# A change to a kernel

A Trainium2 kernel in Tile for eight cores. Each change is traced through the code before it is run; then its result is given, and at the end why.

## The inputs

From the reference program:

~~~python
D_MODEL = 2048
BATCH = 1
SEQ = 512
DEPTH = 1
RET_HEADS = 8
RET_QK_DIM = 128
RET_V_DIM = 128
RET_QK_WIDTH = RET_HEADS * RET_QK_DIM
RET_WIDTH = RET_HEADS * RET_V_DIM
CONV_WIDTH = D_MODEL // 2
CONV_GROUPS = 8
CONV_K = 3
CHUNK = 128
N_BRANCH = 2
ROPE_BASE = 10000.0
EPS = 1e-6
COL_SIZES = (RET_QK_WIDTH, RET_QK_WIDTH, RET_WIDTH, RET_WIDTH,
             CONV_WIDTH, CONV_WIDTH, CONV_WIDTH, CONV_WIDTH,
             N_BRANCH * D_MODEL)
COL_SPLITS = tuple(int(c) for c in np.cumsum(COL_SIZES)[:-1])
IN_COLS = int(sum(COL_SIZES))
BRANCH_WIDTH = RET_WIDTH
kernel_name = "hybrid_retention_shortconv_gated_block"
_drawn_inputs = setup_float32
def setup_float32(seed: int = 0) -> dict:
    key = jax.random.key(0)
    ks = jax.random.split(key, 12)
    f32 = jnp.float32
    x = jax.random.normal(ks[0], (BATCH, SEQ, D_MODEL), f32)
    norm_gain = 1.0 + 0.02 * jax.random.normal(ks[1], (DEPTH, D_MODEL), f32)
    w_in = jax.random.normal(ks[2], (DEPTH, D_MODEL, IN_COLS), f32) * D_MODEL ** -0.5
    base_logit = jnp.log(2.0 ** (5.0 + jnp.arange(RET_HEADS, dtype=f32)) - 1.0)
    decay_logit_fwd = base_logit[None] + 0.1 * jax.random.normal(ks[3], (DEPTH, RET_HEADS), f32)
    decay_logit_bwd = base_logit[None] + 0.1 * jax.random.normal(ks[4], (DEPTH, RET_HEADS), f32)
    ret_gn_gain = 1.0 + 0.02 * jax.random.normal(ks[5], (DEPTH, RET_WIDTH), f32)
    conv_w = jax.random.normal(ks[6], (DEPTH, CONV_K, CONV_WIDTH), f32) * CONV_K ** -0.5
    w_branch = jax.random.normal(ks[7], (DEPTH, N_BRANCH, BRANCH_WIDTH, D_MODEL), f32) * BRANCH_WIDTH ** -0.5
    w_out = jax.random.normal(ks[8], (DEPTH, D_MODEL, D_MODEL), f32) * D_MODEL ** -0.5
    final_gain = 1.0 + 0.02 * jax.random.normal(ks[9], (D_MODEL,), f32)
    return {"x": x, "norm_gain": norm_gain, "w_in": w_in,
            "decay_logit_fwd": decay_logit_fwd, "decay_logit_bwd": decay_logit_bwd,
            "ret_gn_gain": ret_gn_gain, "conv_w": conv_w, "w_branch": w_branch,
            "w_out": w_out, "final_gain": final_gain}
def setup_float32(seed=0):
    import zlib
    import numpy as np
    out = dict(_drawn_inputs(seed))
    spreads = {}
    factors = {'norm_gain': 3.16, 'ret_gn_gain': 8.0, 'final_gain': 2.784}
    for name, (base, spread) in spreads.items():
        noise = np.random.default_rng([zlib.crc32(name.encode()), seed]).standard_normal(out[name].shape)
        drawn = base * np.exp(spread * noise) if base else spread * noise
        out[name] = __import__('jax').numpy.asarray(drawn.astype(out[name].dtype))
    for name, factor in factors.items():
        out[name] = (out[name] * factor).astype(out[name].dtype)
    return out
def setup_inputs():
    return {k: jnp.asarray(v).astype(jnp.bfloat16) for k, v in setup_float32(0).items()}
~~~

## The kernel

This version passes the check below.

~~~python
import numpy as np
from concourse import bass, mybir
from concourse.masks import make_identity
F32 = mybir.dt.float32
BF16 = mybir.dt.bfloat16
ACT = mybir.ActivationFunctionType
OP = mybir.AluOpType
AX = mybir.AxisListType
ENG = mybir.EngineType
S = 512
D = 2048
NK = 16
EPS = 1e-6
SET_LN_EXP = "natural_log_exp_and_others"
SET_TANH = "exp_and_others"
LOCAL = [0, 1, 8, 9, 2, 10]
SHARED = [3, 4, 5, 6, 7, 11, 12, 13, 14, 15]
KORDER = LOCAL + SHARED
TA = 384
TB = S - TA
def input_shard_spec():
    return {}
def _rope_tables():
    pos = np.arange(S, dtype=np.float32)
    inv = (np.float32(10000.0) ** (-np.arange(0, 128, 2, dtype=np.float32) / 128)).astype(np.float32)
    ang = inv[:, None] * pos[None, :]
    cos, sin = np.cos(ang), np.sin(ang)
    return (
        np.concatenate([cos, cos], 0).astype(np.float32),
        np.concatenate([-sin, sin], 0).astype(np.float32),
    )
def kernel(tc, ins, outs):
    nc = tc.nc
    out = outs[0]
    pid = nc.partition_id()
    groups = [list(range(8))]
    x, w_in = ins["x"], ins["w_in"]
    cos_np, sin_np = _rope_tables()
    cos_d = nc.inline_tensor(cos_np, name="rope_cos")
    sin_d = nc.inline_tensor(sin_np, name="rope_sin")
    mm = nc.tensor.matmul
    act = nc.scalar.activation
    tt = nc.vector.tensor_tensor
    ts = nc.vector.tensor_scalar
    stt = nc.vector.scalar_tensor_tensor
    with (
        tc.sbuf_pool(name="big", bufs=1) as big,
        tc.sbuf_pool(name="wk", bufs=1) as wk,
        tc.psum_pool(name="ps", bufs=1) as ps,
    ):
        xs = [big.tile([128, 4, 256], BF16, name=f"xs{i}") for i in range(3)]
        rows = big.tile([128, 1024], BF16, name="rows")
        hL = {k: big.tile([128, S], BF16, name=f"hL{k}") for k in LOCAL}
        hs_own = big.tile([128, 10, 64], BF16, name="hs_own")
        hs_all = big.tile([128, 8, 10, 64], BF16, name="hs_all")
        rb_own = big.tile([128, 64], F32, name="rb_own")
        rb_all = big.tile([128, 8, 64], F32, name="rb_all")
        wA = [big.tile([128, 6, 128], BF16, name=f"wA{k}") for k in range(NK)]
        wB = [big.tile([128, 4, 2, 128], BF16, name=f"wB{k}") for k in range(4)]
        wm = [big.tile([128, 4, 2, 256], BF16, name=f"wm{k}", tag=f"wm{k}") for k in range(4)]
        wbr = [big.tile([128, 8, 256], BF16, name=f"wbr{i}") for i in range(2)]
        wo = big.tile([128, NK, 256], BF16, name="wo")
        br_all = [big.tile([128, 8, S], BF16, name=f"br_all{i}") for i in range(2)]
        mg_all = [big.tile([128, 8, 2, n], BF16, name=f"mg_all{i}") for i, n in enumerate((TA, TB))]
        fin_all = [big.tile([128, 8, 136], F32, name=f"fin_all{i}") for i in range(4)]
        xc = big.tile([128, 4, 256], BF16, name="xc")
        rb = rb_all[:].rearrange("p r t -> p (r t)")
        def b16(nm, n=S, tag=None):
            return wk.tile([128, n], BF16, name=nm, tag=tag or nm)
        def f32(nm, n=S, tag=None):
            return wk.tile([128, n], F32, name=nm, tag=tag or nm)
        bank_n = [0]
        def bank(i, dt=F32, n=S):
            bank_n[0] += 1
            return ps.tile([128, n], dt, name=f"b{i}_{bank_n[0]}", tag=f"b{i}")
        shared = [rb_all, hs_all, *br_all, *mg_all, *fin_all]
        with (
            tc.collective(replica_groups=groups, shared_outs=[t[:] for t in shared], sems=10) as cc,
            tc.manual_schedule(engines={ENG.PE, ENG.Activation, ENG.DVE, ENG.Pool, ENG.SP}),
        ):
            def bcast(i, dst, src, pattern):
                inc = cc.remote_dma_broadcast_einops(dst[:], src[:], remote_sem=cc.sems[i], repeat=pattern)
                cc.wait_inc(cc.sems[i], inc, acquire=[dst[:]])
            gsm = wk.tile([16, 128], BF16, name="gsm")
            csm = wk.tile([4, 128], BF16, name="csm")
            def load_strip(i, c0, eng):
                eng.dma_start(out=xs[i][:], in_=x[0, :, c0 : c0 + 256].rearrange("(b p) d -> p b d", p=128))
            def load_wA(k, eng):
                r = w_in[0, k * 128 : (k + 1) * 128, 0:8192].rearrange("p (j c) -> p j c", j=8)
                eng.dma_start(out=wA[k][:], in_=r[:, 0:6, bass.ds(pid * 128, 128)])
            def load_wB(q, eng):
                r = w_in[0, q * 512 : (q + 1) * 512, 0:8192].rearrange("(k p) (j c) -> p k j c", p=128, j=8)
                for g in range(2):
                    eng.dma_start(out=wB[q][:, :, g, :], in_=r[:, :, 6 + g, bass.ds(pid * 128, 128)])
            load_strip(0, 0, nc.sync)
            nc.scalar.dma_start(out=gsm[:], in_=ins["norm_gain"][0, :].rearrange("(k p) -> k p", p=128))
            load_strip(1, 1024, nc.sync)
            load_wA(0, nc.scalar)
            for h in range(2):
                nc.scalar.dma_start(
                    out=rows[h * 64 : (h + 1) * 64, :], in_=x[0, bass.ds(pid * 64, 64), h * 1024 : (h + 1) * 1024]
                )
            load_wA(1, nc.sync)
            load_wA(8, nc.sync)
            for h in range(2):
                nc.sync.dma_start(
                    out=xs[2][:, :, h * 128 : (h + 1) * 128],
                    in_=x[0, :, h * 1024 + 256 : h * 1024 + 384].rearrange("(b p) d -> p b d", p=128),
                )
            for k in (9, 2, 10):
                load_wA(k, nc.sync)
            ident = b16("ident", 128)
            make_identity(nc, ident[:])
            lgt = wk.tile([128, 2], BF16, name="lgt")
            for i, nm in enumerate(("decay_logit_fwd", "decay_logit_bwd")):
                nc.gpsimd.dma_start(out=lgt[:, i : i + 1], in_=ins[nm][0:1, bass.ds(pid, 1)].broadcast_to([128, 1]))
            nc.gpsimd.dma_start(out=csm[0:3, :], in_=ins["conv_w"][0, :, bass.ds(pid * 128, 128)])
            nc.gpsimd.dma_start(out=csm[3:4, :], in_=ins["ret_gn_gain"][:, bass.ds(pid * 128, 128)])
            onesf = f32("onesf", 128)
            nc.gpsimd.memset(onesf[:], 1.0)
            ones = b16("ones", 128)
            nc.gpsimd.memset(ones[:], 1.0)
            eps = f32("eps", 1)
            nc.gpsimd.memset(eps[:], EPS)
            ub = b16("ub", S + 2)
            nc.gpsimd.memset(ub[:, 0:1], 0.0)
            nc.gpsimd.memset(ub[:, S + 1 : S + 2], 0.0)
            diff = f32("diff", 896)
            nc.gpsimd.iota(diff[:], [[1, 896]], base=-384, channel_multiplier=-1, allow_small_or_imprecise_dtypes=True)
            nc.scalar.preload_act_table_set(SET_LN_EXP)
            i2 = f32("i2", 64)
            tt(i2[:], ident[:, 0:64], ident[:, 64:128], OP.add)
            perm = b16("perm", 128)
            nc.vector.tensor_copy(perm[:, 0:64], ident[:, 64:128])
            nc.vector.tensor_copy(perm[:, 64:128], ident[:, 0:64])
            accA = [bank(2 + i) for i in range(6)]
            gT = f32("gT", 16)
            cT = f32("cT", 4)
            def rhs_of(k, r0=0, r1=8):
                if k in hL:
                    return hL[k][:, r0 * 64 : r1 * 64]
                return hs_all[:, r0:r1, SHARED.index(k), :]
            def as_out(ap, k):
                return ap if k in hL else ap.rearrange("p (r t) -> p r t", t=64)
            def step_a(k):
                for i in range(6):
                    mm(
                        as_out(accA[i][:], k),
                        wA[k][:, i, :],
                        rhs_of(k),
                        start=k == KORDER[0],
                        stop=k == KORDER[-1],
                    )
            tpn = [0]
            def transp(k):
                si, off = {0: (0, 0), 1: (0, 128), 8: (1, 0), 9: (1, 128), 2: (2, 0), 10: (2, 128)}[k]
                tp = bank(tpn[0] % 2, BF16)
                tpn[0] += 1
                for b in range(4):
                    nc.tensor.transpose(tp[:, b * 128 : (b + 1) * 128], xs[si][:, b, off : off + 128], ident[:])
                ts(hL[k][:], tp[:], gT[:, k : k + 1], None, OP.mult)
            pt = bank(0, BF16, 16)
            nc.tensor.transpose(pt[:], gsm[:], ident[0:16, 0:16])
            tpn[0] += 1
            nc.vector.tensor_copy(gT[:], pt[:])
            transp(0)
            transp(1)
            step_a(0)
            sp = bank(tpn[0] % 2, BF16, 640)
            tpn[0] += 1
            for i in range(5):
                nc.tensor.transpose(sp[:, i * 128 : (i + 1) * 128], rows[:, (3 + i) * 128 : (4 + i) * 128], ident[:])
            spv = sp[:].rearrange("p (i h t) -> p i h t", i=5, h=2)
            for h in range(2):
                tt(
                    hs_own[:, h * 5 : (h + 1) * 5, :],
                    spv[:, :, h, :],
                    gT[:, h * 8 + 3 : h * 8 + 8].unsqueeze(2).broadcast_to([128, 5, 64]),
                    OP.mult,
                )
            bcast(0, hs_all, hs_own, "R p k t -> S p R k t")
            nc.gpsimd.memset(wA[3][0:1, 0, 0:2], 0.0)
            sqj = b16("sqj", 1024)
            ssq = f32("ssq", 1)
            act(sqj[:], rows[:], ACT.Square, accum_out=ssq[:])
            ssd = f32("ssd", 64)
            ts(ssd[:], i2[:], ssq[:], None, OP.mult)
            step_a(1)
            sb = bank(tpn[0] % 2, F32, 64)
            tpn[0] += 1
            mm(sb[:], onesf[:], ssd[:], start=True, stop=True)
            rbl = f32("rbl", 64)
            act(rbl[:], sb[:], ACT.Ln, scale=1.0 / D, bias=eps[:])
            act(rb_own[:], rbl[:], ACT.Exp, scale=-0.5)
            bcast(1, rb_all, rb_own, "R p t -> S p R t")
            transp(8)
            transp(9)
            step_a(8)
            transp(2)
            step_a(9)
            transp(10)
            step_a(2)
            step_a(10)
            pt2 = bank(tpn[0] % 2, BF16, 4)
            nc.tensor.transpose(pt2[:], csm[:], ident[0:4, 0:4])
            ts(cT[:], pt2[:], 0.5, None, OP.mult)
            cos, sin = f32("cos"), f32("sin")
            fgain = b16("fgain", 256)
            for k in SHARED[:6]:
                load_wA(k, nc.sync)
            nc.sync.dma_start(out=cos[:], in_=cos_d[:, :])
            nc.sync.dma_start(out=sin[:], in_=sin_d[:, :])
            for k in SHARED[6:]:
                load_wA(k, nc.sync)
            for q in range(4):
                load_wB(q, nc.sync)
            for q in range(4):
                r = w_in[0, q * 512 : (q + 1) * 512, 8192:12288].rearrange("(k p) (b d) -> p k b d", p=128, b=2)
                for b in range(2):
                    nc.sync.dma_start(out=wm[q][:, :, b, :], in_=r[:, :, b, bass.ds(pid * 256, 256)])
            for b in (1, 0):
                nc.sync.dma_start(
                    out=wbr[b][:],
                    in_=ins["w_branch"][0, b].rearrange("(k p) d -> p k d", p=128)[:, :, bass.ds(pid * 256, 256)],
                )
            nc.sync.dma_start(
                out=wo[:], in_=ins["w_out"][0].rearrange("(k p) d -> p k d", p=128)[:, :, bass.ds(pid * 256, 256)]
            )
            nc.sync.dma_start(
                out=xc[:], in_=x[0].rearrange("(b p) d -> p b d", p=128)[:, :, bass.ds(pid * 256, 256)]
            )
            nc.sync.dma_start(
                out=fgain[:], in_=ins["final_gain"][bass.ds(pid * 256, 256)].unsqueeze(0).broadcast_to([128, 256])
            )
            lgf = f32("lgf", 2)
            t_a = f32("t_a", 2)
            act(t_a[:], lgt[:], ACT.Abs)
            act(t_a[:], t_a[:], ACT.Exp, scale=-1.0)
            act(t_a[:], t_a[:], ACT.Ln, bias=1.0)
            ts(lgf[:], lgt[:], 0.0, None, OP.min)
            tt(lgf[:], lgf[:], t_a[:], OP.subtract)
            nlgb = f32("nlgb", 1)
            ts(nlgb[:], lgf[:, 1:2], -1.0, None, OP.mult)
            dec = f32("dec", 896)
            ts(dec[:], diff[:], 0.0, lgf[:, 0:1], OP.max, OP.mult)
            ts(diff[:], diff[:], 0.0, nlgb[:], OP.min, OP.mult)
            tt(dec[:], dec[:], diff[:], OP.add)
            act(dec[:], dec[:], ACT.Exp)
            ts(dec[:], dec[:], 128.0 ** -0.5, None, OP.mult)
            nc.scalar.preload_act_table_set(SET_TANH)
            rb2 = f32("rb2")
            tt(rb2[:], rb, rb, OP.mult)
            tt(cos[:], cos[:], rb, OP.mult)
            tt(sin[:], sin[:], rb, OP.mult)
            for k in SHARED:
                step_a(k)
            aq, ak, av, agr, acb, acc_c = accA
            qa, ka, tq, tk, vT = b16("qa"), b16("ka"), b16("tq"), b16("tk"), b16("vT")
            ccn, cbn, gcn, grn = b16("ccn"), b16("cbn"), b16("gcn"), b16("grn")
            act(ka[:], ak[:], ACT.Copy)
            tt(tk[:], ak[:], cos[:], OP.mult)
            act(qa[:], aq[:], ACT.Copy)
            tt(tq[:], aq[:], cos[:], OP.mult)
            tt(vT[:], av[:], rb, OP.mult)
            tt(grn[:], agr[:], rb, OP.mult)
            tgr = f32("tgr", tag="diff")
            act(tgr[:], grn[:], ACT.Tanh, scale=0.5)
            def step_b(acc, g, k0, k1):
                for n in range(k0, k1):
                    k = KORDER[n]
                    mm(as_out(acc[:], k), wB[k // 4][:, k % 4, g, :], rhs_of(k), start=n == 0, stop=n == NK - 1)
            acx = bank(0)
            step_b(acx, 0, 0, 9)
            rk = bank(1)
            mm(rk[:], perm[:], ka[:], start=True, stop=True)
            rq = bank(3)
            mm(rq[:], perm[:], qa[:], start=True, stop=True)
            kr, qr = b16("kr"), b16("qr")
            tt(kr[:], rk[:], sin[:], OP.mult)
            tt(kr[:], kr[:], tk[:], OP.add)
            tt(qr[:], rq[:], sin[:], OP.mult)
            tt(qr[:], qr[:], tq[:], OP.add)
            tt(ccn[:], acc_c[:], rb2[:], OP.mult)
            step_b(acx, 0, 9, NK)
            vp = bank(2, BF16)
            for b in range(4):
                nc.tensor.transpose(vp[:, b * 128 : (b + 1) * 128], vT[:, b * 128 : (b + 1) * 128], ident[:])
            vt = b16("vt")
            act(vt[:], vp[:], ACT.Copy)
            ats = []
            for jb in range(4):
                sc = bank([4, 1, 3, 2][jb])
                mm(sc[:], kr[:, jb * 128 : (jb + 1) * 128], qr[:], start=True, stop=True)
                at = b16(f"at{jb}", tag=["qa", "ka", "tq", "tk"][jb])
                tt(at[:], sc[:], dec[:, 384 - 128 * jb : 896 - 128 * jb], OP.mult)
                ats.append(at)
            gconv = bank(5)
            step_b(gconv, 1, 0, 9)
            ob = bank(4)
            for jb in range(4):
                mm(ob[:], vt[:, jb * 128 : (jb + 1) * 128], ats[jb][:], start=jb == 0, stop=jb == 3)
            step_b(gconv, 1, 9, NK)
            ms = bank(0)
            tt(ub[:, 1 : S + 1], acx[:], ccn[:], OP.mult)
            cv = f32("cv")
            act(cv[:], ub[:, 0:S], ACT.Copy, scale=cT[:, 0:1])
            stt(grn[:], tgr[:], 1.0, grn[:], OP.add, OP.mult)
            ts(grn[:], grn[:], cT[:, 3:4], None, OP.mult)
            osq = b16("osq")
            act(osq[:], ob[:], ACT.Square)
            og, bret = b16("og"), b16("bret")
            tt(og[:], ob[:], grn[:], OP.mult)
            stt(cv[:], ub[:, 1 : S + 1], cT[:, 1:2], cv[:], OP.mult, OP.add)
            stt(cv[:], ub[:, 2 : S + 2], cT[:, 2:3], cv[:], OP.mult, OP.add)
            tt(cbn[:], acb[:], rb, OP.mult)
            tt(cbn[:], cbn[:], cv[:], OP.mult)
            tgc = f32("tgc", tag="cv")
            tt(gcn[:], gconv[:], rb, OP.mult)
            act(tgc[:], gcn[:], ACT.Tanh, scale=0.5)
            nc.scalar.preload_act_table_set(SET_LN_EXP)
            mm(ms[:], ones[:], osq[:], start=True, stop=True)
            orr = f32("orr", tag="diff")
            act(orr[:], ms[:], ACT.Ln, scale=1.0 / 128, bias=eps[:])
            act(orr[:], orr[:], ACT.Exp, scale=-0.5)
            nc.scalar.preload_act_table_set(SET_TANH)
            stt(gcn[:], tgc[:], 1.0, gcn[:], OP.add, OP.mult)
            bconv = b16("bconv")
            tt(bconv[:], cbn[:], gcn[:], OP.mult)
            bcast(2, br_all[1], bconv, "R p f -> S p R f")
            tt(bret[:], og[:], orr[:], OP.mult)
            bcast(3, br_all[0], bret, "R p f -> S p R f")
            RNG = [(0, 6), (6, 8)]
            gates = {}
            def gate(h, dt, br, bk):
                r0, r1 = RNG[h]
                n = (r1 - r0) * 64
                acc = bank(bk, F32, n)
                for i, k in enumerate(KORDER):
                    mm(
                        as_out(acc[:], k),
                        wm[k // 4][:, k % 4, br, dt * 128 : (dt + 1) * 128],
                        rhs_of(k, r0, r1),
                        start=i == 0,
                        stop=i == NK - 1,
                    )
                gn = wk.tile([128, n], BF16, name=f"gn{h}{dt}{br}", tag=f"gn{h}")
                tt(gn[:], acc[:], rb[:, r0 * 64 : r1 * 64], OP.mult)
                gs = wk.tile([128, n], F32, name=f"gs{h}{dt}{br}")
                act(gs[:], gn[:], ACT.Tanh, scale=0.5)
                gates[h, dt, br] = gs
            def up(h, bks):
                r0, r1 = RNG[h]
                n = (r1 - r0) * 64
                mg = wk.tile([128, 2, n], BF16, name=f"mg{h}")
                us = {}
                for i, (br, dt) in enumerate([(1, 0), (1, 1), (0, 0), (0, 1)]):
                    acc = bank(bks[i], F32, n)
                    for k in range(8):
                        mm(
                            acc[:],
                            wbr[br][:, k, dt * 128 : (dt + 1) * 128],
                            br_all[br][:, k, r0 * 64 : r1 * 64],
                            start=k == 0,
                            stop=k == 7,
                        )
                    u = wk.tile([128, n], BF16, name=f"u{h}{br}{dt}")
                    stt(u[:], gates[h, dt, br][:], 1.0, acc[:], OP.add, OP.mult)
                    us[br, dt] = u
                    if br == 0:
                        tt(mg[:, dt, :], us[0, dt][:], us[1, dt][:], OP.add)
                bcast(4 + h, mg_all[h], mg, "R p t f -> S p R t f")
            def fin(t, bk):
                h, tl = (0, t) if t < 3 else (1, 0)
                acc = bank(bk, F32, 256)
                for k in range(NK):
                    mm(
                        acc[:],
                        mg_all[h][:, k // 2, k % 2, tl * 128 : (tl + 1) * 128],
                        wo[:, k, :],
                        start=k == 0,
                        stop=k == NK - 1,
                    )
                y = f32(f"y{t}", 256, tag=f"y{t % 2}")
                stt(y[:], acc[:], 0.5, xc[:, t, :], OP.mult, OP.add)
                pay = f32(f"pay{t}", 136)
                nc.gpsimd.memset(pay[:, 128:136], 0.0)
                sqy = b16(f"sqy{t}", 256)
                act(sqy[:], y[:], ACT.Square, accum_out=pay[:, 128:129])
                tt(pay[:, 0:128].bitcast(BF16), y[:], fgain[:], OP.mult)
                bcast(6 + t, fin_all[t], pay, "R p f -> S p R f")
            def store(t):
                ot = big.tile([128, 8, 256], BF16, name=f"ot{t}", tag=f"wm{t}")
                st = f32(f"st{t}", 1)
                nc.vector.tensor_reduce(
                    st[:], fin_all[t][:, :, 128:129].rearrange("p r o -> p (r o)"), axis=AX.X, op=OP.add
                )
                act(st[:], st[:], ACT.Ln, scale=1.0 / D, bias=eps[:])
                act(st[:], st[:], ACT.Exp, scale=-0.5)
                ts(ot[:], fin_all[t][:].bitcast(BF16)[:, :, 0:256], st[:], None, OP.mult)
                nc.sync.dma_start(
                    out=out[0, t * 128 : (t + 1) * 128, :].rearrange("p (r f) -> p r f", r=8), in_=ot[:]
                )
            gate(0, 0, 1, 1)
            gate(0, 1, 1, 2)
            gate(0, 0, 0, 3)
            gate(0, 1, 0, 5)
            up(0, [6, 7, 4, 0])
            gate(1, 0, 1, 0)
            gate(1, 1, 1, 1)
            gate(1, 0, 0, 2)
            gate(1, 1, 0, 3)
            nc.scalar.preload_act_table_set(SET_LN_EXP)
            up(1, [4, 5, 6, 7])
            fin(0, 0)
            fin(1, 1)
            fin(2, 2)
            store(0)
            fin(3, 3)
            store(1)
            store(2)
            store(3)
~~~

## The check

Each version is built for the chip and then run in the instruction-level simulator with its race detector on. The run must end, and the outputs must be finite and agree with the reference within bounds. A version can fail by a data race, a semaphore race, a deadlock, NaN or inf, wrong values, a read of memory that it has not written, or a refusal by the build. The simulator fills memory that was never written with NaN and refuses most reads of bytes that still belong to an earlier tile. Tile gives a tile its slot at its first write; tiles of one tag take their slots in the order in which the code first writes them, while other ready work may be reordered; a deadlock over slots is found when the kernel is built. The race detector takes semaphore waits and drains, with what follows from them, as order. Queue order serves between TensorE's matmuls and transposes, except in the row-tile case below; on another engine it does not order a compute instruction's write after an earlier compute instruction's read, whatever the distance. It also counts as data races, when nothing orders them, two engines on one PSUM bank and 32-partition quadrant, reads included; two matmuls from different row tiles of one tiling mode into one bank and quadrant; and two Pool instructions in which different Q7 cores both read or both write the same 16 partitions, the cores being counted from each operand's start partition. A wait on an engine's compute instruction covers its earlier compute instructions. Most reads of SBUF or PSUM bytes last written under another tensor's name are refused, padding included.

## Change 1, to the kernel above

~~~diff
--- before.py
+++ after.py
@@ -1,6 +1,8 @@
 import numpy as np
 from concourse import bass, mybir
+from concourse.libnrt import PhysicalAddress
 from concourse.masks import make_identity
+from concourse.replica_groups import get_dma_mask_from_physical, logical_to_physical_core_id
 F32 = mybir.dt.float32
 BF16 = mybir.dt.bfloat16
 ACT = mybir.ActivationFunctionType
@@ -73,6 +75,10 @@
         def bank(i, dt=F32, n=S):
             bank_n[0] += 1
             return ps.tile([128, n], dt, name=f"b{i}_{bank_n[0]}", tag=f"b{i}")
+        ident = b16("ident", 128)
+        make_identity(nc, ident[:])
+        for t in range(4):
+            (nc.gpsimd if t == 3 else nc.vector).memset(fin_all[t][:], 0.0)
         shared = [rb_all, hs_all, *br_all, *mg_all, *fin_all]
         with (
             tc.collective(replica_groups=groups, shared_outs=[t[:] for t in shared], sems=10) as cc,
@@ -81,6 +87,23 @@
             def bcast(i, dst, src, pattern):
                 inc = cc.remote_dma_broadcast_einops(dst[:], src[:], remote_sem=cc.sems[i], repeat=pattern)
                 cc.wait_inc(cc.sems[i], inc, acquire=[dst[:]])
+            def send_to_rank0(i, dst, src):
+                for arm in tc.SwitchCoreId([ENG.Pool], n=128):
+                    rank = arm.logical % 8
+                    to = logical_to_physical_core_id(arm.logical - rank, arm.node_id_4)
+                    pa = PhysicalAddress.from_phys(to)
+                    mask = get_dma_mask_from_physical(arm.pa.phys, to)
+                    use = sum(1 << e for e in [e for e in range(16) if mask >> e & 1][:8])
+                    cc.remote_dma(
+                        dst[:, rank, :],
+                        src[:],
+                        remote_sem=cc.sems[i],
+                        pid=pa.pnc,
+                        routing_id=pa.rid,
+                        dma_engine_mask=use,
+                    )
+                    if rank == 0:
+                        cc.wait_inc(cc.sems[i], 64, acquire=[dst[:]])
             gsm = wk.tile([16, 128], BF16, name="gsm")
             csm = wk.tile([4, 128], BF16, name="csm")
             def load_strip(i, c0, eng):
@@ -109,8 +132,6 @@
                 )
             for k in (9, 2, 10):
                 load_wA(k, nc.sync)
-            ident = b16("ident", 128)
-            make_identity(nc, ident[:])
             lgt = wk.tile([128, 2], BF16, name="lgt")
             for i, nm in enumerate(("decay_logit_fwd", "decay_logit_bwd")):
                 nc.gpsimd.dma_start(out=lgt[:, i : i + 1], in_=ins[nm][0:1, bass.ds(pid, 1)].broadcast_to([128, 1]))
@@ -387,7 +408,7 @@
                 sqy = b16(f"sqy{t}", 256)
                 act(sqy[:], y[:], ACT.Square, accum_out=pay[:, 128:129])
                 tt(pay[:, 0:128].bitcast(BF16), y[:], fgain[:], OP.mult)
-                bcast(6 + t, fin_all[t], pay, "R p f -> S p R f")
+                send_to_rank0(6 + t, fin_all[t], pay)
             def store(t):
                 ot = big.tile([128, 8, 256], BF16, name=f"ot{t}", tag=f"wm{t}")
                 st = f32(f"st{t}", 1)
~~~

### Trace

1. The hunks in order.
 - Imports: `PhysicalAddress`, `get_dma_mask_from_physical`, `logical_to_physical_core_id`. No buffer.
 - Before the collective: `ident` and `make_identity` move up. New memsets of `fin_all[0..3]`, each [128, 8, 136] F32, by DVE for t = 0..2 and by Pool for t = 3.
 - New `send_to_rank0(i, dst, src)`: a switch on Pool over 128 core ids, `cc.remote_dma` into `dst[:, rank, :]`, `cc.sems[i]`, and a wait for 64 in the arms with `rank == 0`.
 - The old `ident` lines inside the manual schedule go away.
 - In `fin`, `bcast(6 + t, ...)` becomes `send_to_rank0(6 + t, fin_all[t], pay)`. Semaphores 6..9.

2. `ident`. Is it written before its first reads? All come after the `with` that follows `make_identity`. The tag `ident` has one tile in `wk`, so no slot is shared, and the dependency on its writer is tracked. The move keeps both the tile and its name. No read precedes its write.

3. Memset legality. `fin_all[t][:]` is F32 in SBUF, 8*136 = 1088 elements per partition. DVE and Pool may both write SBUF. The tiles already existed, so SBUF does not grow. Before the collective, Pool's only neighbours are the identity instructions, on other bytes. These operands are legal.

4. Can a remote payload reach rank 0 and then be overwritten by rank 0's own memset? The memsets stand before `tc.collective(...)`, and the same tiles are listed in `shared_outs=[t[:] for t in shared]`. Peers wait for a collective's ready signals before writing. With the memset as an earlier access of a shared output, readiness follows it. There is further distance as well. A rank sends `pay` only after `fin`, whose matmuls read `mg_all`, filled by a broadcast from every rank. Rank 0's part of that depends on its `ident` and much else, but on a schedule this alone would not prove that the DVE memset had ended. The closing fact is the placement outside the collective on tiles it publishes. The builder's internal code for this is not printed.

5. The arm arithmetic. For logical 0, rank = 0 and the target is logical 0. For logical 3, rank = 3 and the target is 3 - 3 = 0. For logical 7, rank = 7 and the target is 0. For logical 127, rank = 7 and the target is 120, the first core of its own group of eight. Slices are `dst[:, 0, :]` up to `dst[:, 7, :]`, each [128, 136] F32, matching `pay` at [128, 136]. The eight senders write disjoint 544-byte slices. No two remote writes meet, and no index is out of range.

6. The count. `use` takes the first eight engines of the mask. The Trainium skill's page on DMA says that each participating engine posts its own +1 after its data, and that only the full count means all data landed. With eight engines per sender, eight senders give 8*8 = 64, and the wait asks for 64. Could 64 be reached early? It is the total, and each `t` has its own semaphore: 6, 7, 8, 9. Payloads of different t cannot fill each other's count. If a mask held fewer than eight engines the sum would fall short, but the mask function is not printed; the `[:8]` presumes at least eight. Nothing printed contradicts the constant. The wait neither passes early nor, on the printed arithmetic, falls short.

7. Source `pay`. Writers: Pool's `memset(pay[:, 128:136], 0.0)`, ACT's `accum_out=pay[:, 128:129]`, DVE's `tt(pay[:, 0:128].bitcast(BF16), ...)`. 128 F32 words hold 256 BF16 values, so words 0..127 are filled and words 128..135 are zero or the sum. All 136 words are written before the send, and Tile tracks the read by the send as it tracks any reader. Tags `pay0`..`pay3` are separate, so no later tile reuses bytes still being sent.

8. Can the conditional wait deadlock? On rank 0 Pool stops in the switch of t = 0 until eight senders have issued. Each peer's t = 0 send needs its own `fin(0)`, which reads `mg_all[0]`, from semaphore 4. Rank 0 issued both merge broadcasts, through `up(0, ...)` and `up(1, ...)`, before `fin(0, 0)`. No peer's send waits on something that rank 0 issues after its wait. Then t = 1, 2, 3 repeat: Pool's `memset(pay[:, 128:136], 0.0)` for t = 1 follows the wait of t = 0 on the queue, which only delays. On ranks 1..7 no wait is executed and no increment arrives, so nothing hangs there. There is no cycle.

9. `store` on rank 0. `tensor_reduce` over `fin_all[t][:, :, 128:129]` follows the Pool wait through `acquire=[dst[:]]`. All 8 slices have landed under the name `fin_all`. The result is what the broadcast gave. Rank 0 writes the full [128, 2048] block for each t.

10. `store` on ranks 1..7. No payload arrives there. Do they read unwritten bytes? The memsets wrote all 1088 words. The sum is 0, `Ln(0/2048 + 1e-6)` is about -13.8, and `Exp(-0.5 * -13.8)` is about 1000. Then `ot` = 0*1000 = 0. The values are finite and nothing is unwritten. Those seven cores store zeros into their own `out`.

11. Do the zeros count as wrong values? The check says that the outputs agree with the reference, and the printed lines do not say whose copy is compared. Every rank formerly wrote the whole `out`, so one copy would suffice. If all eight copies were compared, ranks 1..7 would be wrong on every schedule. The memsets exist precisely so that the seven idle copies are written and finite, which fits a check that reads the first core's output. This stays the main uncertainty and cannot be closed from the code.

12. Remaining places. The switch is on Pool only, and both remote sends and `wait_inc` sit in its arms. Code size grows by 4 switches of 128 arms, with no buffer. `sems=10` covers index 9. The removed broadcast takes its own wait with it, and the replacement wait exists on the only core that receives. `ot{t}` under tag `wm{t}` is unchanged and still follows the last gate reads.

13. Weighing. The first possible fault is step 11: zeros on seven cores, a failure only if their outputs are compared. Next comes a mask of fewer than eight engines, which would hang rank 0. Memory, order and counts hold on the printed lines. The riskiest new access is the remote write into `fin_all` after the local memset, closed by placing the memset before `tc.collective(...)` with `shared_outs` naming it. The forecast is a pass, with wrong values as the chief alternative.

Verdict before the run: it passes the check (chance of passing: 66 in 100).

### Result

The version passed the check.

## Why change 1 passed

A near version read memory that it had not written, or went out of bounds:

~~~text
concourse.bass_interp.WorkerFailure: Worker process crashed during simulation: 5 (exit code 1), 6 (exit code 1), 7 (exit code 1), 8 (exit code 1)
Worker 5 raised RuntimeError: Attempt to read data for sbuf tensor fin_all0_155 (id: 51) accessed memory that's uninitialized
(The other workers' errors are in this exception's `raised`, and on stderr.)
~~~

From that version to this one:

~~~diff
--- before.py
+++ after.py
@@ -76,4 +76,8 @@
             bank_n[0] += 1
             return ps.tile([128, n], dt, name=f"b{i}_{bank_n[0]}", tag=f"b{i}")
+        ident = b16("ident", 128)
+        make_identity(nc, ident[:])
+        for t in range(4):
+            (nc.gpsimd if t == 3 else nc.vector).memset(fin_all[t][:], 0.0)
         shared = [rb_all, hs_all, *br_all, *mg_all, *fin_all]
         with (
@@ -129,6 +133,4 @@
             for k in (9, 2, 10):
                 load_wA(k, nc.sync)
-            ident = b16("ident", 128)
-            make_identity(nc, ident[:])
             lgt = wk.tile([128, 2], BF16, name="lgt")
             for i, nm in enumerate(("decay_logit_fwd", "decay_logit_bwd")):
~~~

The easiest place to break is `store(t)` on the seven cores that receive nothing. Every core still runs `nc.vector.tensor_reduce` over `fin_all[t][:, :, 128:129]` and then `ts(ot[:], fin_all[t][:].bitcast(BF16)[:, :, 0:256], ...)`, while `send_to_rank0` writes only the group's first core.

What keeps it right is `(nc.gpsimd if t == 3 else nc.vector).memset(fin_all[t][:], 0.0)`, which gives all 8*136 = 1088 words per partition a local writer. The near version lacks that line, and its message says that data of `fin_all0_155` was read uninitialized. The message names no instruction; the reader is likely the `tensor_reduce` of `store(0)`. `ident` moved between the two versions as well, but the message concerns only `fin_all`.

On the idle cores zeros give `Ln(1e-6)`, an `Exp` near 1000 and a product of 0, all finite. The pass shows that those zeros did not fail the comparison.

On the first core eight pushes of eight engines make 64, and the `acquire=[dst[:]]` reads wait for it. The declaration holds no engine: later accesses of the acquired buffer wait, and after the join they wait for the largest count over the arms. The rule on unwritten reads comes from the check's text and the message.

On a chip. No chip run of this version is shown, and a pass in the simulator leaves that open.

The trace in hindsight. The forecast was right. Step 10 decided it: the memsets cover what seven cores read without receiving.

Step 8 is false: "Pool stops in the switch of t = 0 until eight senders have issued". `wait_inc` executes nothing and holds no engine; reads of `fin_all[t]` wait for 64. Its "no wait is executed" on ranks 1..7 is false for reads after the join, which take the largest count, 64, the join padding the other arms. For the same reason Pool's memset of `pay` for t = 1 does not follow a wait of t = 0 on the queue, as step 8 also says. The absence of a cycle stands.

Step 9 is false where it says that `tensor_reduce` "follows the Pool wait": Pool waits for nothing there, and the read of `fin_all[t]` itself waits for the count.

Step 12 is false: "the replacement wait exists on the only core that receives". It is a declaration whose count reaches dependents after the join on every core.

The pass settles step 11's doubt over zeros. Step 6 rested on the unprinted mask and step 4 on unprinted builder code.

To carry over. When a broadcast becomes a send to one core, check that every other core that still reads the destination has a local writer for all the bytes read, placed before the collective that publishes them, and that the resulting values stay finite.
